# A change to a kernel

A Trainium2 kernel in raw Bass. Each change is traced through the code before it is run; then its result is given, and at the end why.

## The inputs

From the reference program:

~~~python
D_MODEL = 1024
BATCH = 1
SEQ = 512
DEPTH = 1
CHUNK = 64
HEAD_DIM = 64
D_A = 384
HEADS_A = D_A // HEAD_DIM
D_B = 256
HEADS_B = D_B // HEAD_DIM
D_C = 384
HEADS_C = D_C // HEAD_DIM
D_MIX = D_A + D_B + D_C
IN_COLS = 2 * D_A + 3 * D_B + 2 * D_C
CONV_A_WIDTH = 31
CONV_B_WIDTH = 3
SG_BLOCK = 128
PEER_HEADS = 8
D_KEY = 256
N_KEYS = 128
N_EXPERTS = N_KEYS * N_KEYS
TOPK = 16
PEER_BLOCK = 128
PLE_DIM = 256
EPS = 1e-6
D_MIX_2 = D_MODEL
SB_HEADS = 8
SB_HEAD_DIM = 64
SB_WIDTH = SB_HEADS * SB_HEAD_DIM
POOL_WINDOWS = (2, 4, 8, 16)
POOL_GROUPS = len(POOL_WINDOWS)
POOL_WIDTH = D_MIX_2 - SB_WIDTH
POOL_GROUP_DIM = POOL_WIDTH // POOL_GROUPS
IN_PROJ_COLS = 3 * SB_WIDTH + POOL_WIDTH
Q_BLOCK = 128
N_MEM = 256
MEM_HEADS = 4
MEM_HEAD_DIM = D_MODEL // MEM_HEADS
N_EXPERTS_2 = 32
TOP_K = 4
D_FF = D_MODEL
SWIGLU_LIMIT = 7.0
SWIGLU_ALPHA = 1.702
MOE_BLOCK = 128
RMS_EPS = 1e-5
_drawn_inputs = setup_inputs
def setup_inputs(seed=0):
    out = dict(first_inputs(seed))
    for name, value in second_inputs(seed + 1).items():
        if name != "x":
            out[name + "_2"] = value
    return out
def setup_inputs(seed=0):
    import zlib
    import numpy as np
    out = dict(_drawn_inputs(seed))
    spreads = {}
    factors = {'ln_c_b': 2.682,
     'g_mem_q_2': 2.695,
     'b_expert_in_2': 8.0,
     'b_expert_out_2': 8.0,
     'ln_a_b': 2.706,
     'g_ple': 2.695,
     'g_ffn': 3.083}
    for name, (base, spread) in spreads.items():
        noise = np.random.default_rng([zlib.crc32(name.encode()), seed]).standard_normal(out[name].shape)
        drawn = base * np.exp(spread * noise) if base else spread * noise
        out[name] = jnp.asarray(drawn.astype(out[name].dtype))
    for name, factor in factors.items():
        out[name] = (out[name] * factor).astype(out[name].dtype)
    return out
~~~

## The kernel

This version passes the check below. Parts that the changes do not touch are left out, as marked.

~~~python
from contextlib import ExitStack
from itertools import chain
import numpy as np
import concourse.bass as bass
from concourse import mybir
ALU = mybir.AluOpType
ACT = mybir.ActivationFunctionType
F32 = mybir.dt.float32
BF16 = mybir.dt.bfloat16
F16 = mybir.dt.float16
I32 = mybir.dt.int32
U32 = mybir.dt.uint32
AX = mybir.AxisListType.X
P = 128
S = 512
D = 1024
NT = S // P
# ... lines 18 to 20 left out
TA, TB, TC = D_A // P, D_B // P, D_C // P
# ... lines 22 to 25 left out
PH = 8
NK = 128
TOPK = 16
# ... lines 29 to 36 left out
NE = 32
EK = 4
FF = 1024
EPS1, EPS2 = 1e-6, 1e-5
CHUNK = 4096
NOVER = 29
NBO = 32
BATCH = 8
OVER_AT = NE * P
MAXO = (S - 64) // 64
def capacity(p):
    return 64 + 32 * (p < 16) + 32 * (p < 3) + 32 * (p == NE - 1)
LONG = (3, 4, 5, 0, 6, 7, 8, 1, 9, 10, 11, 2, 12, 13, 14)
ORDER = [NE - 1] + [p for i, p in enumerate(LONG) for p in (p, 16 + i)]
ORDER.insert(NE - 2, 15)
# ... lines 52 to 92 left out
        self.at = {label: start + i + 1 for i, label in enumerate(self.labels)}
# ... lines 94 to 97 left out
def build(nc, t, out):
    ctx = ExitStack()
    with ctx:
        def sb(name, shape, dt=F32):
            return ctx.enter_context(nc.sbuf_tensor(name, shape, dt))
        def sem(name):
            return ctx.enter_context(nc.semaphore(name))
        arena = sb("arena", [P, 9 * CHUNK])
        wring = [arena[:, i * CHUNK:(i + 1) * CHUNK] for i in range(4)]
        tok = arena[:, 4 * CHUNK:5 * CHUNK].rearrange("p (t d) -> p t d", t=NT)
        X = arena[:, 5 * CHUNK:9 * CHUNK]
# ... lines 109 to 113 left out
        grow = sb("grow", [P, D])
        stat = sb("stat", [P, 128])
        bank = ctx.enter_context(nc.psum_tensor("banks", [P, 8, NC], F32))
        def const(name, lo=0, hi=None):
            o, w = _C[name]
            return cst[:, o + lo:o + (w if hi is None else hi)]
        def param(name, lo=0, hi=None):
            o, w = _Q[name]
            return par[:, o + lo:o + (w if hi is None else hi)]
        ident = const("ident")
        xn_dram = nc.dram_tensor("ffn_rows", (S, D), F32).ap()
        moe_dram = nc.dram_tensor("moe_rows", (S, D), F32).ap()
        y_dram = nc.dram_tensor("expert_rows", (OVER_AT + NBO * 64, D), F32).ap()
        pe_done = sem("pe_done")
        dve_done = sem("dve_done")
        act_done = sem("act_done")
        pool_done = sem("pool_done")
        first_in = sem("first_in")
        param_in = sem("param_in")
        late_in = sem("late_in")
        rows_filled = sem("rows_filled")
        row_in = sem("row_in")
        chunk_in = [sem(f"chunk_in{i}") for i in range(4)]
        at = {"pe": 0, "dve": 0, "act": 0, "pool": 0, "late": 0, "row": 0}
        def steps(eng, labels):
            s = Steps(at[eng], labels)
            at[eng] = s.end()
            return s
# ... lines 142 to 149 left out
        nth = [place[0:i + 1].count(place[i]) for i in range(len(chunks))]
# ... lines 151 to 158 left out
        def over(x, n, p=P):
# ... lines 160 to 198 left out
            def add(self, eng, i, n):
                eng.wait_ge(pe_done, self.pe["p", i, n])
                hv = h[:, i, n * NC:(n + 1) * NC]
                nc.vector.tensor_tensor(hv, hv, bank[:, self.sums[i][n], :], ALU.add).then_inc(dve_done, 1)
# ... lines 203 to 214 left out
        def region(lo, n):
            return X[:, lo:lo + n]
# ... lines 217 to 236 left out
        VAL, GATE, BG, CG, XB, U = 0, TA, 2 * TA, 2 * TA + TB, 2 * TA + 2 * TB, 2 * TA + 3 * TB
# ... lines 238 to 240 left out
        ac = steps("act", [x for i in range(NT) for x in (("sq", i), ("sd", i))])
        pe = steps("pe", [("t", i, hf) for i in range(NT) for hf in range(2)])
        dvl = []
# ... lines 244 to 248 left out
        dv = steps("dve", dvl)
        with nc.Block() as block:
            @block.sync
            def _(sp):
                for i in range(NT):
                    sp.dma_start(h[:, i, :], t["x"][0][i * P:(i + 1) * P, :]).then_inc(x_in[i], 16)
                    if i == 0:
                        sp.dma_start(cst[:, :], t["consts"][:, :]).then_inc(first_in, 16)
                        sp.dma_start(par[:, :], t["params"][:, :]).then_inc(param_in, 16)
                load_chunk(sp, 0)
                load_chunk(sp, 1)
            @block.scalar
            def _(eng):
                for i in range(NT):
                    eng.wait_ge(x_in[i], 16)
                    nc.scalar.activation(tok[:, i, :], h[:, i, :], ACT.Square, accum_out=stat[:, i:i + 1]).then_inc(act_done, 1)
                    eng.wait_ge(act_done, ac["sq", i])
                    if i == 0:
                        eng.wait_ge(first_in, 16)
                    nc.scalar.activation(stat[:, 4 + i:5 + i], stat[:, i:i + 1], ACT.Sqrt, scale=1.0 / D,
                                         bias=const("eps", 0, 1)).then_inc(act_done, 1)
# ... lines 270 to 288 left out
            def _(eng):
                for i in range(NT):
                    eng.wait_ge(dve_done, dv["scale", i])
                    for hf in range(2):
                        for k in range(4):
                            kk = 4 * hf + k
                            mm = nc.tensor.transpose(bank[:, 2 * i + hf, k * P:(k + 1) * P], tok[:, i, kk * P:(kk + 1) * P], ident)
                        mm.then_inc(pe_done, 1)
# ... lines 297 to 303 left out
        VJ = 8 + NT - 1
        NJ = len(jobs)
# ... lines 306 to 311 left out
        dv = steps("dve", [("pad", c) for c in range(TA)] + [("glu", c) for c in range(TA)]
                   + [x for k in range(WA) for x in V_LN.get(k, []) + [("tap", k, c) for c in range(TA)]]
                   + [("am", 0), ("am", 1), ("ar", 0), ("as", 0), ("u1", 0), ("u2", 0)] + [("u1", 1, i) for i in range(TC)] + [("u2", 1)]
                   + [("ar", 1, 0), ("ar", 1, 1), ("as", 1, 0), ("ar", 1, 2), ("as", 1, 1), ("as", 1, 2)])
        ac = steps("act", [x for j in range(NJ) for x in [("z", j)] + (["vsq"] if j == VJ + 1 else [])
                           + (["vsd"] if j == VJ + 2 else [])] + [("asq", 0), ("asd", 0), ("asq", 1)]
                   + [("silu", 0, c) for c in range(TA)] + [("asd", 1, c) for c in range(TA)] + [("silu", 1, c) for c in range(TA)])
# ... lines 319 to 518 left out
        GK = PH * TOPK
        PAIR = 2
        HALF = P // 2
        BLOCK = P // 4
        HT = GK // 2
# ... lines 524 to 550 left out
        hot = region(o + 512, 2 * TOPK * TOPK)
# ... lines 552 to 599 left out
        for tt in range(NT):
# ... lines 601 to 670 left out
        for i, (pair, _, rest) in enumerate(Q_PAIRS):
# ... lines 672 to 733 left out
        row_at = at["row"]
        at["row"] += 32
        SCALE = (D // MH) ** -0.5
        W = 2 * P
        MU = KD * W
        TILES = [(0, 1), (2,), (3,)]
# ... lines 740 to 768 left out
        w_loaded = [sem(f"w_loaded{i}") for i in range(9)]
# ... lines 770 to 779 left out
        WS = [len(x) * P for x in TILES]
# ... lines 781 to 799 left out
        WIDTH = [[W, P], [P, P, P], [P, P, P, P]]
# ... lines 801 to 841 left out
        pel, acl, dvl, pol = [], [], [], []
# ... lines 843 to 1031 left out
        for tt in range(NT):
# ... lines 1033 to 1116 left out
        def mid_sp(sp):
# ... lines 1118 to 1130 left out
            for j, unit in enumerate(unit_order):
# ... lines 1132 to 1158 left out
                if unit == ("o2", LAST, 3):
                    fills = 0
                    any_rows = region(8192, 2 * D).rearrange("p (t d) -> p t d", t=2)
                    for i in range(OVER_AT, OVER_AT + NBO * 64, W):
                        sp.dma_start(y_dram[i:i + W, :].rearrange("(t p) d -> p t d", p=P), any_rows).then_inc(rows_filled, 16)
                        fills += 1
# ... lines 1165 to 1171 stand in the diff
                    sp.wait_ge(*when("pool", ("less", LAST, 3)))
                    router_loads(sp)
# ... lines 1174 to 1256 left out
        def early_pe(eng, s, mo=None):
# ... lines 1258 to 2230 left out
        R = region(o, NT * NE).rearrange("p (t e) -> p t e", t=NT)
        o += NT * NE
        rowhot_at = o
        rowhot = region(o, NT * EK * P // 2).bitcast(F16).rearrange("p (c r) -> p c r", c=NT * EK)
        o += NT * EK * P // 2
        poshot = region(o, NT * EK * NE // 2).bitcast(F16).rearrange("p (c b) -> p c b", c=NT * EK)
# ... lines 2237 to 2243 left out
        key, pos, cntf, cape, spare, nb2, bend2, bst2 = (region(o + i * NE, NE) for i in range(8))
        o += 8 * NE
        oge = region(o, NE * MAXO).rearrange("p (e j) -> p e j", e=NE)
        o += NE * MAXO
        NPAIR = NT * EK
        rsel, psel, caps, beyond, rowa, r2, r64, q2, b2sel, base1, base2, gap = (region(o + i * NPAIR, NPAIR) for i in range(12))
# ... lines 2250 to 2257 left out
        def small(lo, n, dt=F32, rows_=P):
            return extra[0:rows_, lo:lo + n] if dt == F32 else extra[0:rows_, lo:lo + n].bitcast(dt)
        gk = small(0, NPAIR)
        srow = small(16, NPAIR, I32)
        posf = small(32, NE)
        expert_at = small(64, NE, I32)
        slots = small(96, NE, I32)
# ... lines 2265 to 2272 stand in the diff
        xg = picked[:, 0:D]
        xT = work[:, 0:D].rearrange("p (k m) -> p k m", k=KD)
# ... lines 2275 to 2279 left out
        GB, UB, YB, HB, XB = (0, 2), (1, 3), (4, 3), (5, 0), 6
# ... lines 2281 to 2283 left out
        parts = [[(0, 64)] + ([(64, capacity(p) - 64)] if capacity(p) > 64 else []) for p in ORDER]
        pieces = [sum(nrows // 32 for x in parts[0:i] for _, nrows in x[1:]) for i in range(NE + 1)]
        seconds = [sum(len(x) - 1 for x in parts[0:i]) for i in range(NE + 1)]
        w_used = [sem(f"w_used{c}") for c in range(6)]
        rows_in = sem("rows_in")
        curs_ready = sem("curs_ready")
        pool_turn = sem("pool_turn")
        x_t = sem("x_t")
        x_e = sem("x_e")
        hot2_ready = sem("hot2_ready")
# ... lines 2294 to 2299 left out
        act_ok = [sem(f"act_ok{i}") for i in range(2)]
        h_t = [sem(f"h_t{i}") for i in range(2)]
        h_e = [sem(f"h_e{i}") for i in range(2)]
# ... lines 2303 to 2314 stand in the diff
            return 16 * ((6 * s + c) // 9 + 1)
        def after(eng, sem_, count):
            if not isinstance(count, int) or count > 0:
# ... lines 2318 to 2330 stand in the diff
            n = eng.value_load(live2[0:1, 0:1], min_val=0, max_val=NOVER)
            with eng.Fori(0, NBO // BATCH) as batch:
                with eng.If(batch * BATCH < n):
                    with eng.Fori(0, BATCH) as i:
# ... lines 2335 to 2340 left out
                    eng.nop()
            return n
# ... lines 2343 to 2349 stand in the diff
                        if s == 1:
                            sp.wait_ge(dve_done, dv["eati"])
                        e6 = sp.value_load(expert_at[0:1, p:p + 1], min_val=0, max_val=NE - 1) * 6
                    for c in ((0, 1, 3, 4, 2, 5) if s == 1 else range(6)):
# ... lines 2354 to 2360 left out
                        if i == 8:
                            sp.wait_ge(pe_done, pe["slots2"])
                            sp.wait_ge(dve_done, dv["gk"])
                        if i >= 9:
                            sp.wait_ge(w_used[(i - 9) % 6], (i - 9) // 6 + 1)
                        src = ew[c, :, :] if s == 0 else ew[bass.ds(e6 + c, 1), :, :].rearrange("o p n -> p (o n)")
                        sp.dma_start(slot(placed(s, c)), src).then_inc(w_loaded[placed(s, c)], 16)
# ... lines 2368 to 2397 stand in the diff
                    eng.sem_inc(pool_turn, 1)
# ... lines 2399 to 2405 stand in the diff
                for k in range(KD):
                    for tt in range(NT):
# ... lines 2408 to 2434 left out
                def transpose_rows(cap, i):
                    for k in range(4):
                        mm = nc.tensor.transpose(bank[:, XB + i, k * P:k * P + cap], xg[0:cap, (4 * i + k) * P:(4 * i + k + 1) * P],
                                                 ident[0:cap, 0:cap])
                    mm.then_inc(x_t, 1)
# ... lines 2440 to 2451 left out
                def out_of(i, nrows, c, w, ks=range(4)):
                    nj = 8 * nrows // P
                    hv = hT[i].rearrange("p (j m) -> p j m", j=4)
                    for k in ks:
                        kk = c % 2 * 4 + k
                        for tile, lo, width in tiles(nrows):
                            mm = nc.tensor.matmul(bank[tile, YB[i], 0:width], hv[:, kk % nj, kk // nj * nrows:(kk // nj + 1) * nrows],
                                                  w[:, k * D + lo:k * D + lo + width], start=kk == 0, stop=False, skip_group_check=True)
                    return mm
                def bias(b_, nrows, col, one_hot):
                    for tile, lo, width in tiles(nrows):
                        mm = nc.tensor.matmul(bank[tile, b_, 0:width], one_hot[:, 0:nrows], b3[:, col + lo:col + lo + width],
                                              start=False, stop=True, skip_group_check=True)
                    return mm
# ... lines 2466 to 2472 stand in the diff
                    last = len(parts[s]) - 1
                    eng.wait_ge(x_e, 2 * s + 2)
                    for c in range(4):
                        b_, col, done = ((GB, 0, gate_done), (UB, FF, up_done))[c // 2]
                        eng.wait_ge(w_loaded[placed(s, c)], loads(s, c))
# ... lines 2478 to 2489 left out
                        if s == 0 and c == 3:
                            eng.wait_ge(dve_done, dv["blkhot2"])
                            for c2 in range(NPAIR):
# ... lines 2493 to 2507 stand in the diff
                    after(eng, y_out[0], s)
                    eng.wait_ge(w_loaded[placed(s, 4)], loads(s, 4))
                    out_of(0, 64, 4, w[4], range(2))
                    eng.wait_ge(h_e[0], 2 * s + 2)
# ... lines 2512 to 2520 left out
                    if last == 0:
                        mm.then_inc(w_used[5], 1)
                    bias(YB[0], 64, 2 * FF, one_hot).then_inc(y_done[0], 1)
                    if last:
                        nrows = parts[s][1][1]
                        eng.wait_ge(h_e[1], pieces[s + 1])
# ... lines 2527 to 2557 stand in the diff
                nc.scalar.activation(tv[:, :, EK:2 * EK], tv[:, :, EK:2 * EK], ACT.Exp).then_inc(act_done, 1)
                def copy_rows(cap, count):
                    eng.wait_ge(x_t, count)
                    nc.scalar.activation(xT[:, 4:8, 0:cap], bank[:, XB + 1, :].rearrange("p (k m) -> p k m", k=4)[:, :, 0:cap],
                                         ACT.Copy).then_inc(x_e, 1)
                def sigmoid(i, nrows, nth):
                    width = D * nrows // P
                    eng.wait_ge(gate_ok[i], nth)
                    nc.scalar.activation(act_[i][:, 0:width], gsb_[i][:, 0:width], ACT.Sigmoid, scale=1.702).then_inc(sig_ok[i], 1)
                def copy_act(i, q, nth):
                    eng.wait_ge(h_t[i], nth)
                    nc.scalar.activation(piece(hT[i], q), piece(bank[:, HB[q], :], q), ACT.Copy).then_inc(h_e[i], 1)
                def store(i, nrows, nth, row):
                    width = D * nrows // P
                    eng.wait_ge(y_done[i], nth)
                    nc.scalar.activation(ysb[i][:, 0:width], bank[:, YB[i], 0:width], ACT.Copy).then_inc(y_out[i], 1)
                    eng.wait_ge(y_out[i], nth)
                    for n in range(P // nrows):
                        dst = y_dram[row:row + nrows, n * width:(n + 1) * width] if isinstance(row, int) else \
# ... lines 2577 to 2605 stand in the diff
                    ins.then_inc(dve_done, 1)
                def copy_rows(cap, count):
                    eng.wait_ge(x_t, count)
                    nc.vector.tensor_copy(xT[:, 0:4, 0:cap], bank[:, XB, :].rearrange("p (k m) -> p k m", k=4)[:, :, 0:cap])\
                      .then_inc(x_e, 1)
# ... lines 2611 to 2618 left out
                V(nc.vector.tensor_copy(tok16, over(const("tok"), NE)))
# ... lines 2620 to 2675 left out
                def capacities(out, p_, n):
# ... lines 2677 to 2681 left out
                    eng.wait_ge(dve_done, dv["cap3", n])
                    V(nc.vector.tensor_scalar(out, out, 32.0, 64.0, ALU.mult, ALU.add))
                    eng.wait_ge(dve_done, dv["cap4", n])
                eng.wait_ge(dve_done, dv["psel"])
# ... lines 2686 to 2691 stand in the diff
                V(nc.vector.tensor_tensor(poshot, line(const("iota", 0, NE), NPAIR, NE), over(psel, NE), ALU.is_equal))
                eng.wait_ge(dve_done, dv["poseq"])
                ph4 = poshot.rearrange("p (t k) b -> p t (k b)", t=NT)
                V(nc.vector.tensor_tensor(ph4, ph4, over(const("tok"), EK * NE), ALU.mult))
# ... lines 2696 to 2703 left out
                eng.wait_ge(dve_done, dv["oge"])
                V(nc.vector.tensor_reduce(nb2, oge, AX, ALU.add))
                eng.wait_ge(dve_done, dv["nb2"])
                V(nc.vector.tensor_tensor_scan(out=bend2, data0=const("ones", 0, NE), data1=nb2, initial=0.0, op0=ALU.mult, op1=ALU.add))
# ... lines 2708 to 2713 stand in the diff
                V(nc.vector.tensor_reduce(b2sel, per_pair(oh2), AX, ALU.add))
                V(nc.vector.tensor_tensor(r2, rsel, caps, ALU.subtract))
                eng.wait_ge(dve_done, dv["r2"])
# ... lines 2717 to 2730 left out
                V(nc.vector.tensor_tensor(bh4, bh4, over(const("tok"), EK * NBO), ALU.mult))
# ... lines 2732 to 2755 left out
                def clip_gate(i, nrows, nth):
                    width = D * nrows // P
                    eng.wait_ge(gate_done[i], nth)
                    nc.vector.tensor_scalar(gsb_[i][:, 0:width], bank[:, GB[i], 0:width], 7.0, None, ALU.min).then_inc(gate_ok[i], 1)
                def gated(i, nrows, nth):
                    width = D * nrows // P
                    eng.wait_ge(sig_ok[i], nth)
                    nc.vector.tensor_tensor(act_[i][:, 0:width], act_[i][:, 0:width], gsb_[i][:, 0:width], ALU.mult).then_inc(mul_ok[i], 1)
                def activate(i, pieces, nth, before_, stored_before):
                    eng.wait_ge(up_done[i], nth)
                    eng.wait_ge(mul_ok[i], nth)
                    after(eng, y_st[i], stored_before)
                    for q in range(pieces):
                        u, a = piece(usb[i], q), piece(act_[i], q)
# ... lines 2770 to 2777 stand in the diff
                    for i, (_, nrows) in enumerate(parts[s]):
                        gated(i, nrows, nth[i])
                    if s == 0:
                        eng.wait_ge(pe_done, pe["slots2"])
                        V(nc.vector.tensor_scalar(slots2[:, 0:NBO], bank[0:64, HB[0], 0:NBO], float(S), None, ALU.add))
# ... lines 2783 to 2855 stand in the diff
    a = np.asarray(a)
    a = a.reshape(tiles, P, -1)
    return np.ascontiguousarray(a.transpose(1, 0, 2)).reshape(P, -1)
def kernel(**inputs):
# ... lines 2860 to 2864 left out
    parts = {
# ... lines 2866 to 2898 left out
~~~

## The check

Each version is built for the chip and then run in the instruction-level simulator with its race detector on. The run must end, and the outputs must be finite and agree with the reference within bounds. A version can fail by a data race, a semaphore race, a deadlock, NaN or inf, wrong values, a read of memory that it has not written, or a refusal by the build. The simulator fills memory that was never written with NaN and refuses most reads of bytes that still belong to an earlier tile. The race detector takes semaphore waits and drains, with what follows from them, as order. Queue order serves between TensorE's matmuls and transposes, except in the row-tile case below; on another engine it does not order a compute instruction's write after an earlier compute instruction's read, whatever the distance. It also counts as data races, when nothing orders them, two engines on one PSUM bank and 32-partition quadrant, reads included; two matmuls from different row tiles of one tiling mode into one bank and quadrant; and two Pool instructions in which different Q7 cores both read or both write the same 16 partitions, the cores being counted from each operand's start partition. A wait on an engine's compute instruction covers its earlier compute instructions. Most reads of SBUF or PSUM bytes last written under another tensor's name are refused, padding included.

## Change 1, to the kernel above

~~~diff
--- before.py
+++ after.py
@@ -1165,7 +1165,8 @@
                     by_position = y_dram[0:OVER_AT, :].rearrange("(q r) d -> r q d", r=P)
                     for cap, positions in ((64, range(16, NE - 1)), (96, list(range(3, 16)) + [NE - 1])):
                         for q in positions:
-                            sp.dma_start(by_position[cap:P, q, :], any_rows[0:P - cap, q % 2, :]).then_inc(rows_filled, 16)
+                            filled_from = 0 if q == ORDER[-1] else cap
+                            sp.dma_start(by_position[filled_from:P, q, :], any_rows[0:P - filled_from, q % 2, :]).then_inc(rows_filled, 16)
                             fills += 1
                 if unit == ("mq", LAST, 3):
                     sp.wait_ge(*when("pe", ("ssum", LAST)))
@@ -2265,8 +2266,14 @@
         blk2f = small(128, NBO + 1)
         blk2 = small(161, NBO + 1, I32)
         slots2 = small(194, NBO + 1, I32, 64)
+        lastm, rowf, lpart, glast, gk_rest = (small(1664 + i * NPAIR, NPAIR) for i in range(5))
+        erow = small(1664 + 5 * NPAIR, NPAIR, I32)
+        lsum, gl = (small(1664 + 6 * NPAIR + i * NT, NT) for i in range(2))
+        lrow = small(1664 + 6 * NPAIR + 2 * NT, NT, I32)
+        any2 = small(1664 + 6 * NPAIR + 3 * NT, 1)
         hot = sb("hot", [3 * NE, NE], BF16)
         live2 = sb("live2", [P, 1], I32)
+        before_last = sb("before_last", [P, 1], I32)
         hot2 = sb("hot2", [3 * NE, 64], BF16)
         curs = sb("curs", [64, 1], I32)
         work = aT[:, :, :].rearrange("p k s -> p (k s)")
@@ -2303,12 +2310,22 @@
         y_done = [sem(f"y_done{i}") for i in range(2)]
         y_out = [sem(f"y_out{i}") for i in range(2)]
         y_st = [sem(f"y_st{i}") for i in range(2)]
-        all_stored = sem("all_stored")
-        all_loaded = sem("all_loaded")
         pe_turn = sem("pe_turn")
         def slot(i):
             return arena[:, i * CHUNK:(i + 1) * CHUNK]
         SLOTS = (0, 1, 2, 3, 4, 6, 7, 8, 5)
+        FINAL = NE - 1
+        LAST_AT = ORDER[FINAL]
+        NOWHERE = 2 * OVER_AT
+        Y_ROWS = OVER_AT + NBO * 64
+        assert capacity(LAST_AT) == 64
+        got = [slot(i)[:, j * D:(j + 1) * D] for i in (3, 6, 4) for j in range(4)]
+        late = [slot(7)[:, j * D:(j + 1) * D] for j in range(NT)]
+        result = [slot(8)[:, j * D:(j + 1) * D] for j in range(NT)]
+        NGOT = len(got)
+        got_in = [sem(f"got_in{j}") for j in range(NGOT)]
+        late_rows_in = [sem(f"late_rows_in{j}") for j in range(NT)]
+        out_stored = sem("out_stored")
         def placed(s, c):
             return SLOTS[(6 * s + c) % 9]
         def loads(s, c):
@@ -2318,13 +2335,20 @@
                 eng.wait_ge(sem_, count)
         dvl = ["ones16", "lt16", "tok16", "lgT", "lg"] + [("mx", i) for i in range(NT)] + [("ix", i) for i in range(NT)] + ["tf", "tsub"]
         dvl += [("oh", i) for i in range(NT)] + ["Mf", "M", "R", "first1", "first2", "firsthot", "key", "cntf", "above", "pos", "slots0", "eqp", "eqe", "eat", "eati", "hot"]
-        dvl += ["selr", "rsel", "selp", "psel", ("cap1", 0), ("cap2", 0), ("cap3", 0), ("cap4", 0), "beyond", "rowa", "rowhot", "poseq", "poshot"]
+        dvl += ["selr", "rsel", "selp", "psel", ("cap1", 0), ("cap2", 0), ("cap3", 0), ("cap4", 0), "beyond", "lastm", "rowa", "rowhot", "poseq", "poshot"]
         dvl += ["slots"]
-        dvl += [("cap1", 1), ("cap2", 1), ("cap3", 1), ("cap4", 1), "spare", "spare64", "oge", "nb2", "bend2", "bst2", "live2", "selb", "b2sel", "r2",
+        dvl += [("cap1", 1), ("cap2", 1), ("cap3", 1), ("cap4", 1), "spare", "spare64", "oge", "nb2", "bend2", "bst2", "live2", "any2", "turned2", "turn2", "selb", "b2sel", "r2",
                 "r64", "qge", "q2", "row2", "blk2s", "rowhot2", "blkeq", "blkhot2", "base1", "base2", "gap", "gap2", "frow", "srow",
-                "cmpb", "blk2f", "blk2m", "blk2", "esum", "erec", "gk", "slots2"]
+                "cmpb", "blk2f", "blk2m", "blk2", "esum", "erec", "gk", "slots2", "rowf", "erow", "lpart", "lsum", "lrow", "glast", "gk_rest", "gl"]
         dv = steps("dve", dvl)
         ac = steps("act", ["exp"])
+        EARLY_ADDS = 2
+        end_dv = steps("dve", [("add", tt, k) for tt in range(NT) for k in range(EK)]
+                       + [x for tt in range(NT) for x in [("last", tt)] + ([("rstd", tt - 1), ("scale", tt - 1)] if tt else [])]
+                       + [("rstd", NT - 1), ("scale", NT - 1)])
+        end_ac = steps("act", [x for tt in range(NT) for x in (("sq", tt), ("sd", tt))])
+        at["row"] += 16
+        row_at = at["row"]
         pe = steps("pe", ["lgT", "lg", "cnt", "rank", "slots0", "slots", "slots2"])
         ew = t["expert_w"]
         def each_extra(eng, body):
@@ -2343,7 +2367,7 @@
         with nc.Block() as block:
             @block.sync
             def _(sp):
-                for s, p in enumerate(ORDER):
+                for s, p in enumerate(ORDER[0:FINAL]):
                     if s == 0:
                         e6 = 0
                     else:
@@ -2368,30 +2392,41 @@
                 def body(b):
                     e6 = sp.value_load(blk2[0:1, bass.ds(b, 1)], min_val=0, max_val=NE - 1) * 6
                     for c in range(6):
-                        sp.wait_ge(w_used[c], b + NE)
-                        sp.dma_start(slot(placed(NE, c)), ew[bass.ds(e6 + c, 1), :, :].rearrange("o p n -> p (o n)"))\
-                          .then_inc(w_loaded[placed(NE, c)], 16)
-                n = each_extra(sp, body)
-                for i in range(3):
-                    sp.wait_ge(w_loaded[i], 16 * 22)
+                        sp.wait_ge(w_used[c], b + FINAL)
+                        sp.dma_start(slot(placed(FINAL, c)), ew[bass.ds(e6 + c, 1), :, :].rearrange("o p n -> p (o n)"))\
+                          .then_inc(w_loaded[placed(FINAL, c)], 16)
+                each_extra(sp, body)
+                used_before = sp.value_load(before_last[0:1, 0:1], min_val=1, max_val=FINAL + NOVER)
+                e6 = sp.value_load(expert_at[0:1, LAST_AT:LAST_AT + 1], min_val=0, max_val=NE - 1) * 6
                 for c in range(6):
-                    sp.wait_ge(w_loaded[placed(NE, c)], n * 16 + loads(NE, c) - 16)
-                    sp.sem_inc(all_loaded, 1)
+                    i = 6 * FINAL + c
+                    sp.wait_ge(w_used[(i - 9) % 6], (i - 9) // 6 + 1)
+                    sp.wait_ge(w_used[c], used_before)
+                    sp.dma_start(slot(placed(FINAL, c)), ew[bass.ds(e6 + c, 1), :, :].rearrange("o p n -> p (o n)"))\
+                      .then_inc(w_loaded[placed(FINAL, c)], 16)
+                sp.dma_start(grow[:, :], t["g_final_2"].rearrange("(o d) -> o d", o=1).to_broadcast([P, D]))\
+                  .then_inc(row_in, 16)
+                for tt in range(NT):
+                    sp.wait_ge(dve_done, end_dv["scale", tt])
+                    sp.dma_start(out[0, tt * P:(tt + 1) * P, :], result[tt]).then_inc(out_stored, 16)
+                sp.wait_ge(out_stored, 16 * NT)
             @block.gpsimd
             def _(eng):
                 eng.wait_ge(dve_done, dv["slots0"])
-                for s, p in enumerate(ORDER):
+                def rows_of(p):
+                    cap = capacity(p)
+                    eng.indirect_dma_start(xg[0:cap, :], None, moe_dram, bass.IndirectOffsetOnAxis(ap=slots[0:cap, p:p + 1], axis=0),
+                                           bounds_check=S - 1, oob_is_err=False)\
+                       .then_inc(rows_in, 16)
+                for s, p in enumerate(ORDER[0:FINAL]):
                     if s == 1:
                         eng.wait_ge(dve_done, dv["slots"])
                     if s:
                         eng.wait_ge(x_t, 2 * s)
-                    cap = capacity(p)
-                    eng.indirect_dma_start(xg[0:cap, :], None, moe_dram, bass.IndirectOffsetOnAxis(ap=slots[0:cap, p:p + 1], axis=0),
-                                           bounds_check=S - 1, oob_is_err=False)\
-                       .then_inc(rows_in, 16)
+                    rows_of(p)
                 eng.wait_ge(dve_done, dv["slots2"])
                 def body(b):
-                    eng.wait_ge(x_t, b * 2 + 2 * NE)
+                    eng.wait_ge(x_t, b * 2 + 2 * FINAL)
                     eng.sem_inc(pool_turn, 1)
                     eng.tensor_copy(curs[:, :], slots2[:, bass.ds(b, 1)]).then_inc(curs_ready, 1)
                     eng.wait_ge(curs_ready, b + 1)
@@ -2399,7 +2434,28 @@
                     eng.indirect_dma_start(xg[0:64, :], None, moe_dram, bass.IndirectOffsetOnAxis(ap=curs[:, :], axis=0),
                                            bounds_check=S - 1, oob_is_err=False)\
                        .then_inc(rows_in, 16)
-                each_extra(eng, body)
+                n = each_extra(eng, body)
+                eng.wait_ge(x_t, n * 2 + 2 * FINAL)
+                eng.sem_inc(pool_turn, 1)
+                rows_of(LAST_AT)
+                def rows_back(dst, index, sem_):
+                    eng.indirect_dma_start(dst, None, y_dram, bass.IndirectOffsetOnAxis(ap=index, axis=0),
+                                           bounds_check=Y_ROWS - 1, oob_is_err=False)\
+                       .then_inc(sem_, 16)
+                eng.wait_ge(dve_done, dv["gl"])
+                for c in range(3, 6):
+                    eng.wait_ge(w_used[c], FINAL)
+                eng.wait_ge(y_st[1], sum(16 * P // x[1][1] for x in parts if len(x) > 1))
+                eng.wait_ge(y_st[0], n * 32 + 32 * FINAL)
+                eng.sem_inc(pool_turn, 1)
+                for i in range(NPAIR):
+                    if i >= NGOT:
+                        eng.wait_ge(dve_done, end_dv["add", (i - NGOT) // EK, (i - NGOT) % EK])
+                    rows_back(got[i % NGOT], erow[:, i:i + 1], got_in[i % NGOT])
+                eng.wait_ge(y_st[0], n * 32 + (32 * FINAL + 32))
+                eng.sem_inc(pool_turn, 1)
+                for tt in range(NT):
+                    rows_back(late[tt], lrow[:, tt:tt + 1], late_rows_in[tt])
             @block.tensor
             def _(eng):
                 eng.wait_ge(late_in, r_at)
@@ -2466,7 +2522,7 @@
                 eng.wait_ge(rows_in, 16)
                 for i in range(2):
                     transpose_rows(capacity(ORDER[0]), i)
-                for s, p in enumerate(ORDER):
+                for s, p in enumerate(ORDER[0:FINAL]):
                     w = [slot(placed(s, c)) for c in range(6)]
                     one_hot = hot[:, p:p + 1].to_broadcast([3 * NE, 64])
                     nth = [s + 1, seconds[s] + 1]
@@ -2493,15 +2549,13 @@
                                 mm = nc.tensor.matmul(bank[0:64, 5, 0:NBO], rowhot2[:, c2, :], blkhot2[:, c2, :],
                                                       start=c2 == 0, stop=c2 == NPAIR - 1)
                             mm.then_inc(pe_done, 1)
-                    if s + 1 < NE:
-                        eng.wait_ge(rows_in, 16 * (s + 2))
-                        transpose_rows(capacity(ORDER[s + 1]), 0)
+                    eng.wait_ge(rows_in, 16 * (s + 2))
+                    transpose_rows(capacity(ORDER[s + 1]), 0)
                     if s == 0:
                         eng.wait_ge(dve_done, dv["slots2"])
                     eng.wait_ge(act_ok[0], 2 * s + 1)
                     transpose_act(0, 0)
-                    if s + 1 < NE:
-                        transpose_rows(capacity(ORDER[s + 1]), 1)
+                    transpose_rows(capacity(ORDER[s + 1]), 1)
                     eng.wait_ge(act_ok[0], 2 * s + 2)
                     transpose_act(0, 1)
                     eng.wait_ge(h_e[0], 2 * s + 1)
@@ -2527,31 +2581,40 @@
                         for c in range(4, 6):
                             out_of(1, nrows, c, w[c]).then_inc(w_used[c], 1)
                         bias(YB[1], nrows, 2 * FF, one_hot).then_inc(y_done[1], 1)
-                wx = [slot(placed(NE, c)) for c in range(6)]
-                def body(b):
-                    eng.wait_ge(rows_in, b * 16 + 16 * (NE + 1))
-                    eng.sem_inc(pe_turn, 1)
-                    for i in range(2):
-                        transpose_rows(64, i)
-                    eng.wait_ge(x_e, b * 2 + 2 * (NE + 1))
+                wx = [slot(placed(FINAL, c)) for c in range(6)]
+                def block_of_64(before, one_hot, ready, more):
+                    eng.wait_ge(x_e, before * 2 + (2 * FINAL + 2))
                     for c in range(4):
                         b_, col, done = ((GB, 0, gate_done), (UB, FF, up_done))[c // 2]
-                        eng.wait_ge(w_loaded[placed(NE, c)], b * 16 + loads(NE, c))
+                        eng.wait_ge(w_loaded[placed(FINAL, c)], before * 16 + loads(FINAL, c))
                         into(b_[0], 0, 64, c, wx[c]).then_inc(w_used[c], 1)
                         if c % 2:
-                            eng.wait_ge(hot2_ready, b + 1)
-                            bias(b_[0], 64, col, hot2).then_inc(done[0], 1)
-                    eng.wait_ge(act_ok[0], b * 2 + (2 * NE + 1))
+                            if ready is not None:
+                                eng.wait_ge(hot2_ready, ready)
+                            bias(b_[0], 64, col, one_hot).then_inc(done[0], 1)
+                    if more:
+                        eng.wait_ge(rows_in, before * 16 + 16 * (FINAL + 2))
+                        eng.sem_inc(pe_turn, 1)
+                        transpose_rows(64, 0)
+                    eng.wait_ge(act_ok[0], before * 2 + (2 * FINAL + 1))
                     transpose_act(0, 0)
-                    eng.wait_ge(act_ok[0], b * 2 + (2 * NE + 2))
+                    if more:
+                        transpose_rows(64, 1)
+                    eng.wait_ge(act_ok[0], before * 2 + (2 * FINAL + 2))
                     transpose_act(0, 1)
-                    eng.wait_ge(h_e[0], b * 2 + (2 * NE + 2))
-                    eng.wait_ge(y_out[0], b + NE)
-                    for c in range(4, 6):
-                        eng.wait_ge(w_loaded[placed(NE, c)], b * 16 + loads(NE, c))
-                        out_of(0, 64, c, wx[c]).then_inc(w_used[c], 1)
-                    bias(YB[0], 64, 2 * FF, hot2).then_inc(y_done[0], 1)
-                each_extra(eng, body)
+                    eng.wait_ge(h_e[0], before * 2 + (2 * FINAL + 1))
+                    eng.wait_ge(y_out[0], before + FINAL)
+                    eng.wait_ge(w_loaded[placed(FINAL, 4)], before * 16 + loads(FINAL, 4))
+                    out_of(0, 64, 4, wx[4], range(2))
+                    eng.wait_ge(h_e[0], before * 2 + (2 * FINAL + 2))
+                    out_of(0, 64, 4, wx[4], range(2, 4)).then_inc(w_used[4], 1)
+                    eng.wait_ge(w_loaded[placed(FINAL, 5)], before * 16 + loads(FINAL, 5))
+                    out_of(0, 64, 5, wx[5]).then_inc(w_used[5], 1)
+                    bias(YB[0], 64, 2 * FF, one_hot).then_inc(y_done[0], 1)
+                def body(b):
+                    block_of_64(b, hot2, b + 1, True)
+                n = each_extra(eng, body)
+                block_of_64(n, hot[:, LAST_AT:LAST_AT + 1].to_broadcast([3 * NE, 64]), None, False)
             @block.scalar
             def _(eng):
                 eng.wait_ge(dve_done, dv["tsub"])
@@ -2577,29 +2640,36 @@
                             y_dram[bass.ds(row, nrows), n * width:(n + 1) * width]
                         eng.dma_start(dst, ysb[i][n * nrows:(n + 1) * nrows, 0:width]).then_inc(y_st[i], 16)
                 copy_rows(capacity(ORDER[0]), 2)
-                for s, p in enumerate(ORDER):
+                for s, p in enumerate(ORDER[0:FINAL]):
                     nth = [s + 1, seconds[s] + 1]
                     for i, (_, nrows) in enumerate(parts[s]):
                         sigmoid(i, nrows, nth[i])
                     for q in range(2):
                         copy_act(0, q, 2 * s + q + 1)
-                    if s + 1 < NE:
-                        copy_rows(capacity(ORDER[s + 1]), 2 * (s + 2))
+                    copy_rows(capacity(ORDER[s + 1]), 2 * (s + 2))
                     if len(parts[s]) > 1:
                         for q in range(parts[s][1][1] // 32):
                             copy_act(1, q, pieces[s] + q + 1)
                     for i, (r0, nrows) in enumerate(parts[s]):
                         store(i, nrows, nth[i], p * P + r0)
+                def block_of_64(before, row, more):
+                    sigmoid(0, 64, before + (FINAL + 1))
+                    for q in range(2):
+                        copy_act(0, q, before * 2 + (2 * FINAL + q + 1))
+                    if more:
+                        copy_rows(64, before * 2 + 2 * (FINAL + 2))
+                    store(0, 64, before + (FINAL + 1), row)
                 def body(b):
-                    copy_rows(64, b * 2 + 2 * (NE + 1))
-                    sigmoid(0, 64, b + (NE + 1))
-                    for q in range(2):
-                        copy_act(0, q, b * 2 + (2 * NE + q + 1))
-                    store(0, 64, b + (NE + 1), b * 64 + OVER_AT)
+                    block_of_64(b, b * 64 + OVER_AT, True)
                 n = each_extra(eng, body)
-                eng.wait_ge(y_st[1], sum(16 * P // x[1][1] for x in parts if len(x) > 1))
-                eng.wait_ge(y_st[0], n * 32 + 32 * NE)
-                eng.sem_inc(all_stored, 1)
+                block_of_64(n, LAST_AT * P, False)
+                for tt in range(NT):
+                    eng.wait_ge(dve_done, end_dv["last", tt])
+                    nc.scalar.activation(result[tt], h[:, tt, :], ACT.Square, accum_out=stat[:, tt:tt + 1])\
+                      .then_inc(act_done, 1)
+                    eng.wait_ge(act_done, end_ac["sq", tt])
+                    nc.scalar.activation(stat[:, 4 + tt:5 + tt], stat[:, tt:tt + 1], ACT.Sqrt, scale=1.0 / D,
+                                         bias=const("eps", 1, 2)).then_inc(act_done, 1)
             @block.vector
             def _(eng):
                 def V(ins):
@@ -2686,6 +2756,7 @@
                 capacities(caps, psel, 0)
                 V(nc.vector.tensor_tensor(beyond, rsel, caps, ALU.is_ge))
                 eng.wait_ge(dve_done, dv["beyond"])
+                V(nc.vector.scalar_tensor_tensor(out=lastm, in0=psel, scalar=float(LAST_AT), in1=beyond, op0=ALU.is_equal, op1=ALU.is_gt))
                 V(nc.vector.scalar_tensor_tensor(out=rowa, in0=beyond, scalar=float(S), in1=rsel, op0=ALU.mult, op1=ALU.add))
                 eng.wait_ge(dve_done, dv["rowa"])
                 V(nc.vector.tensor_tensor(rowhot, line(const("iota"), NPAIR, P), over(rowa, P), ALU.is_equal))
@@ -2708,6 +2779,11 @@
                 eng.wait_ge(dve_done, dv["bend2"])
                 V(nc.vector.tensor_tensor(bst2, bend2, nb2, ALU.subtract))
                 V(nc.vector.tensor_copy(live2[:, :], bend2[:, NE - 1:NE]))
+                V(nc.vector.tensor_scalar(any2, bend2[:, NE - 1:NE], 0.5, FINAL - 1.0, ALU.is_gt, ALU.mult))
+                eng.wait_ge(dve_done, dv["any2"])
+                V(nc.vector.tensor_tensor(any2, any2, bend2[:, NE - 1:NE], ALU.add))
+                eng.wait_ge(dve_done, dv["turned2"])
+                V(nc.vector.tensor_scalar(before_last[:, :], any2, 1.0, None, ALU.add))
                 eng.wait_ge(dve_done, dv["bst2"])
                 V(nc.vector.tensor_tensor(oh2, oh, chosen(bst2.rearrange("p (t o e) -> p t o e", t=1, o=1)), ALU.mult))
                 eng.wait_ge(dve_done, dv["selb"])
@@ -2770,8 +2846,21 @@
                         nc.vector.tensor_scalar(u, piece(bank[:, UB[i], :], q), 7.0, -7.0, ALU.min, ALU.max).then_inc(up_ok[i], 1)
                         eng.wait_ge(up_ok[i], before_ + (q + 1))
                         nc.vector.scalar_tensor_tensor(out=a, in0=u, scalar=1.0, in1=a, op0=ALU.add, op1=ALU.mult).then_inc(act_ok[i], 1)
+                def last_picks():
+                    V(nc.vector.tensor_copy(rowf, srow[:, :]))
+                    eng.wait_ge(dve_done, dv["rowf"])
+                    V(nc.vector.scalar_tensor_tensor(out=erow, in0=lastm, scalar=float(NOWHERE), in1=rowf, op0=ALU.mult, op1=ALU.add))
+                    V(nc.vector.scalar_tensor_tensor(out=lpart, in0=rowf, scalar=-float(NOWHERE), in1=lastm, op0=ALU.add, op1=ALU.mult))
+                    eng.wait_ge(dve_done, dv["lpart"])
+                    V(nc.vector.tensor_reduce(lsum, lpart.rearrange("p (t k) -> p t k", t=NT), AX, ALU.add))
+                    eng.wait_ge(dve_done, dv["lsum"])
+                    V(nc.vector.tensor_scalar(lrow, lsum, float(NOWHERE), None, ALU.add))
+                    V(nc.vector.tensor_tensor(glast, gk[:, :], lastm, ALU.mult))
+                    eng.wait_ge(dve_done, dv["glast"])
+                    V(nc.vector.tensor_tensor(gk_rest, gk[:, :], glast, ALU.subtract))
+                    V(nc.vector.tensor_reduce(gl, glast.rearrange("p (t k) -> p t k", t=NT), AX, ALU.add))
                 stored = [0, 0]
-                for s, p in enumerate(ORDER):
+                for s, p in enumerate(ORDER[0:FINAL]):
                     nth = [s + 1, seconds[s] + 1]
                     for i, (_, nrows) in enumerate(parts[s]):
                         clip_gate(i, nrows, nth[i])
@@ -2783,73 +2872,50 @@
                     for i, (_, nrows) in enumerate(parts[s]):
                         activate(i, nrows // 32, nth[i], 2 * s if i == 0 else pieces[s], stored[i])
                         stored[i] += 16 * P // nrows
-                    if s + 1 < NE:
-                        copy_rows(capacity(ORDER[s + 1]), 2 * s + 3)
+                    copy_rows(capacity(ORDER[s + 1]), 2 * s + 3)
+                    if s == 1:
+                        last_picks()
                 def body(b):
-                    copy_rows(64, b * 2 + (2 * NE + 1))
-                    eng.wait_ge(y_done[0], b + NE)
+                    eng.wait_ge(y_done[0], b + FINAL)
                     nc.vector.tensor_scalar(hot2[:, :], cst[0:3 * NE, _C["emod"][0]:_C["emod"][0] + 64],
                                             blk2f[0:3 * NE, bass.ds(b, 1)], None, ALU.is_equal).then_inc(hot2_ready, 1)
-                    clip_gate(0, 64, b + (NE + 1))
-                    gated(0, 64, b + (NE + 1))
-                    activate(0, 2, b + (NE + 1), b * 2 + 2 * NE, b * 32 + 32 * NE)
-                each_extra(eng, body)
-        got = [region(j * D, D) for j in range(8)]
-        got_in = [sem(f"got_in{j}") for j in range(8)]
-        stored = sem("stored")
-        dv = steps("dve", [x for tt in range(NT) for x in [("add", tt, k) for k in range(EK)]
-                           + ([("rstd", tt - 1), ("scale", tt - 1)] if tt else [])] + [("rstd", NT - 1), ("scale", NT - 1)])
-        ac = steps("act", [x for tt in range(NT) for x in (("sq", tt), ("sd", tt))])
-        at["row"] += 16
-        row_at = at["row"]
-        with nc.Block() as block:
-            @block.gpsimd
-            def _(eng):
-                for n in range(NT * EK):
-                    tt, k = n // EK, n % EK
-                    if n >= 8:
-                        eng.wait_ge(dve_done, dv["add", tt - 8 // EK, k])
-                    eng.indirect_dma_start(got[n % 8], None, y_dram,
-                                           bass.IndirectOffsetOnAxis(ap=srow[:, n:n + 1], axis=0))\
-                       .then_inc(got_in[n % 8], 16)
-            @block.vector
-            def _(eng):
+                    clip_gate(0, 64, b + (FINAL + 1))
+                    gated(0, 64, b + (FINAL + 1))
+                    activate(0, 2, b + (FINAL + 1), b * 2 + 2 * FINAL, b * 32 + 32 * FINAL)
+                    copy_rows(64, b * 2 + (2 * FINAL + 3))
+                n = each_extra(eng, body)
+                def add(i):
+                    tt, k = i // EK, i % EK
+                    eng.wait_ge(got_in[i % NGOT], 16 * (i // NGOT + 1))
+                    if k:
+                        eng.wait_ge(dve_done, end_dv["add", tt, k - 1])
+                    nc.vector.scalar_tensor_tensor(out=h[:, tt, :], in0=got[i % NGOT], scalar=gk_rest[:, i:i + 1],
+                                                   in1=h[:, tt, :], op0=ALU.mult, op1=ALU.add).then_inc(dve_done, 1)
+                def add_last(tt):
+                    eng.wait_ge(late_rows_in[tt], 16)
+                    eng.wait_ge(dve_done, end_dv["add", tt, EK - 1])
+                    nc.vector.scalar_tensor_tensor(out=h[:, tt, :], in0=late[tt], scalar=gl[:, tt:tt + 1],
+                                                   in1=h[:, tt, :], op0=ALU.mult, op1=ALU.add).then_inc(dve_done, 1)
                 def scale(tt):
                     rstd = stat[:, 8 + tt:9 + tt]
-                    eng.wait_ge(act_done, ac["sd", tt])
+                    eng.wait_ge(act_done, end_ac["sd", tt])
                     nc.vector.reciprocal(rstd, stat[:, 4 + tt:5 + tt]).then_inc(dve_done, 1)
-                    eng.wait_ge(dve_done, dv["rstd", tt])
-                    nc.vector.scalar_tensor_tensor(out=tok[:, tt, :], in0=h[:, tt, :], scalar=rstd, in1=grow[:, :],
+                    eng.wait_ge(dve_done, end_dv["rstd", tt])
+                    nc.vector.scalar_tensor_tensor(out=result[tt], in0=h[:, tt, :], scalar=rstd, in1=grow[:, :],
                                                    op0=ALU.mult, op1=ALU.mult).then_inc(dve_done, 1)
+                clip_gate(0, 64, n + (FINAL + 1))
+                gated(0, 64, n + (FINAL + 1))
+                for i in range(EARLY_ADDS):
+                    add(i)
+                activate(0, 2, n + (FINAL + 1), n * 2 + 2 * FINAL, n * 32 + 32 * FINAL)
+                for i in range(EARLY_ADDS, NPAIR):
+                    add(i)
                 eng.wait_ge(row_in, row_at)
                 for tt in range(NT):
-                    for k in range(EK):
-                        n = tt * EK + k
-                        eng.wait_ge(got_in[n % 8], 16 * (n // 8 + 1))
-                        if k:
-                            eng.wait_ge(dve_done, dv["add", tt, k - 1])
-                        nc.vector.scalar_tensor_tensor(out=h[:, tt, :], in0=got[n % 8], scalar=gk[:, n:n + 1],
-                                                       in1=h[:, tt, :], op0=ALU.mult, op1=ALU.add).then_inc(dve_done, 1)
+                    add_last(tt)
                     if tt:
                         scale(tt - 1)
                 scale(NT - 1)
-            @block.scalar
-            def _(eng):
-                for tt in range(NT):
-                    eng.wait_ge(dve_done, dv["add", tt, EK - 1])
-                    nc.scalar.activation(tok[:, tt, :], h[:, tt, :], ACT.Square, accum_out=stat[:, tt:tt + 1])\
-                      .then_inc(act_done, 1)
-                    eng.wait_ge(act_done, ac["sq", tt])
-                    nc.scalar.activation(stat[:, 4 + tt:5 + tt], stat[:, tt:tt + 1], ACT.Sqrt, scale=1.0 / D,
-                                         bias=const("eps", 1, 2)).then_inc(act_done, 1)
-            @block.sync
-            def _(sp):
-                sp.dma_start(grow[:, :], t["g_final_2"].rearrange("(o d) -> o d", o=1).to_broadcast([P, D]))\
-                  .then_inc(row_in, 16)
-                for tt in range(NT):
-                    sp.wait_ge(dve_done, dv["scale", tt])
-                    sp.dma_start(out[0, tt * P:(tt + 1) * P, :], tok[:, tt, :]).then_inc(stored, 16)
-                sp.wait_ge(stored, 16 * NT)
 _RAW = ["x", "w_in", "ln_c_g", "ln_c_b", "w_out", "g_ffn", "w_q", "g_final", "mem_2", "w_pool_2", "g_ffn_2", "w_router_2",
         "b_router_2", "g_final_2"]
 def _channels(a, tiles):
~~~

### Trace

1. The diff, hunk by hunk.
   - Fills: position `ORDER[-1]` is filled from row 0 of `y_dram`.
   - Scratch: `lastm, rowf, lpart, glast, gk_rest, erow, lsum, gl, lrow, any2` at columns 1664 and up of `extra`; new `before_last`.
   - Names: `all_stored` and `all_loaded` go. `FINAL`, `got` (slots 3, 6, 4), `late` (slot 7), `result` (slot 8) and their semaphores come.
   - Labels: `lastm`, `any2`, `turned2`, `turn2`, nine at the tail region, then `end_dv` and `end_ac`.
   - SP: 31 experts, the extras, the last expert's weights, `grow`, the output stores.
   - Pool: 31 gathers, extras, the last gather, 16 `rows_back`, 4 late ones.
   - PE, ACT, DVE: loops cut to 31; on PE and ACT a shared `block_of_64`; on ACT and DVE the closing block merged in.

2. Order and slots. `ORDER` is 31, then 3, 16, 4, 17, …, 14, 30, with 15 inserted at index 30. So `ORDER[30]` = 15, `LAST_AT` = 30 and `capacity(30)` = 64; the assert holds. `placed(31, c)` uses (186+c)%9 = 6, 7, 8, 0, 1, 2, giving slots 7, 8, 5, 0, 1, 2. Expert s=30 uses (180+c)%9 = 0..5, giving slots 0, 1, 2, 3, 4, 6. Slots 3, 4, 6 are therefore idle after s=30, chunks 3, 4, 5.

3. Are the `got` writes ordered after the last reads of those slots? Pool waits `w_used[c]` at 31 for c = 3..5. Uses s=0..30 make 31, so each wait means s=30 has used its chunk. Extras and the last block touch only 7, 8, 5, 0, 1, 2. Closed by `eng.wait_ge(w_used[c], FINAL)`.

4. Weight loads. Extra b waits `w_used[c]` at b+31. Slot 7 at b=0 was last used by s=29, chunk 3, earlier in PE order than s=30 chunk 0; slot 0 by s=30 chunk 0, earlier than chunk 3. For the last expert i = 186..191 gives waits on chunks 3, 4, 5 at 30 and 0, 1, 2 at 31. With n extras `any2` is 30+n, so `before_last` is 31+n; with n=0 it is 1, already met, and the (i-9) waits do the work. With n=29 it is 60, equal to `FINAL + NOVER`. Is `before_last` written before SP reads it? SP has passed `sp.wait_ge(dve_done, dv["gk"])` at i=8, and `turn2` precedes `gk`. `expert_at` is covered by the `eati` wait at s=1.

5. DVE labels against code. After `beyond` comes `lastm`, then `rowa`. After `live2` come `any2`, the add, `before_last`, then `selb`; that is `any2, turned2, turn2, selb`. `last_picks` issues `rowf, erow, lpart, lsum, lrow, glast, gk_rest, gl`, after `slots2` of s=0. All match. Each same-engine read has a wait, which the Trainium skill's Vector page requires: `rowf`, `lpart`, `lsum`, `glast`, `any2`, `turned2`. `lastm` is covered by the later `rowf` wait.

6. Is the arithmetic exact? `lastm` is 1 where `psel` is 30 and `beyond` is 0. `NOWHERE` is 8192 and `Y_ROWS` is 4096+2048 = 6144. A last pick gets `erow` ≥ 8192, out of bounds and skipped. `lsum` is rowf-8192 for a token with such a pick and 0 otherwise, so `lrow` is rowf or 8192. A token picks an expert once, so the sum has at most one term. Integers are below 2^24. Skipped rows leave finite weights or earlier rows in `got` and `late`, multiplied by 0 in `gk_rest` or `gl`. Those bytes belong to `arena`, the same tensor.

7. Do `last_picks` operands survive slot 5 being overwritten by chunk i=8? `srow`, `gk` and the new names are in `extra`, and `psel` and `bend2` are read before `gk`, which gates i=8. Whether columns 1664..1772 of `extra` are free stands in left-out lines (its width and neighbours); nothing printed contradicts it.

8. Gather and transpose counts. Pool's 31 gathers give `rows_in` = 496. At s=30 PE waits 16*32 = 512, met by extra 0 or by `rows_of(LAST_AT)`; both have 64 rows. Pool waits `x_t` at 2b+62, which is what indexes 0..30 give. PE in extra b waits 16b+16*33, the gather after its own. DVE's `copy_rows` count is 2b+65 and ACT's is 2b+66, the two halves of index 32+b. `x_e` is waited at 2b+64. With n=0 the last block waits 64, supplied by the s=30 copies.

9. Does the loop body cycle? DVE waits `y_done[0]` at b+31, writes `hot2`, then waits `gate_done`; PE waits `hot2_ready` b+1 only after its first matmuls. PE waits `act_ok` 2b+63 and 2b+64 from `activate`, which needs only `up_done`, `mul_ok` and old stores. The `h_e` waits 2b+63 and 2b+64 follow from ACT's `copy_act`. ACT's `copy_rows` needs PE's second row transpose, issued before the second `act_ok` wait, but ACT takes `copy_act` q=1 before it. That needs only DVE's second piece and PE's `transpose_act(0, 1)`, so nothing waits round.

10. PSUM banks. Gate bank 0 is also `HB[1]`; the next block's gate matmul waits `x_e`, whose ACT half follows `copy_act` on ACT. Row transposes go to banks 6 and 7, read by copies already counted. Output bank 4 waits `y_out` at before+31. The last block does not use bank 3. No conflict arises.

11. The tail on DVE puts `add(0)` and `add(1)` before the last `activate`. Can that deadlock? They wait `got_in[0]` and `got_in[1]`. Pool's gathers for them need `gl`, `w_used`, `y_st[1]` and `y_st[0]` at 32n+992, all from earlier blocks. Gather 12 waits add 0, 13 waits add 1, 14 waits add 2, which follows `activate`. Late gathers wait 32n+1024, the last store's two DMAs. No cycle. `got_in[0]` at i=12 is waited at 32, correct.

12. End labels: 16 adds; last 0; last 1, rstd 0, scale 0; and so on. The code issues `add_last(tt)` then `scale(tt-1)`, matching. `late` overwrites slot 7 after the last store, hence after all PE reads. `result` in slot 8 is first written by ACT after `end_dv["last", tt]`. DVE rewrites it after `end_ac["sd", tt]`, and SP stores after `scale`. Rows of `h` chain through `dve_done`.

13. Can the early gathers race with the last store in DRAM? ACT writes rows 3840..3903 of `y_dram`, while `rows_back` may run at the same time with source `y_dram`. The rows indexed exclude 3840..3903, since those picks carry 8192 added. So the bytes do not overlap. A detector that counted the whole source would object. For order the printed code settles only that the touched bytes are disjoint.

14. Fills before stores: the fill wait is left out, but extra rows already have the same fill-then-store pattern. The count follows `fills`, which is unchanged.

15. Weighing: counts, labels, slots and banks agree through n=0 and n=29. The riskiest new access is the gather of `y_dram` beside the last store; `erow` with `NOWHERE` and `y_st[0]` at 32n+992 keep its bytes apart and ordered. The leftover doubts are a whole-tensor reading of that gather, which would be a data race, and the width of `extra`. The forecast is a pass.

Verdict before the run: it passes the check (chance of passing: 60 in 100).

### Result

The version failed with a data race.

~~~text
RaceCondition: Single-core race (core 0)
WRITE(expert_rows) without proper synchronization with prior op READ(expert_rows) that updates got_in2 to 16, but this WRITE only waited on got_in2 >= 0. Both are SDMA packets (numbered per (queue, engine) ring, over the whole run, in the order their producers registered them): prior is packet #546 on SWDGE queue 0 (qPoolDynamic) engine 0; current is packets on HWDGE queue of Activation (qActDynamicHW) engines 0,1,2,3,4,5,6,7,8,9,10,11,12,13,14,15 (#130 on engine 0): different DMA queues, and nothing but a waited semaphore orders packets across queues. Remedy: wait the earlier DMA's semaphore  [cut]
Prior Instruction I-16794 :  PL DMACopy out=[dt.float32@arena_set+14336:[[36864, 128], [1, 1024]]] in=[dt.float32@expert_rows_set:[[1024, 6144], [1, 1024]], dt.int32@extra_set+1746:[[2560, 128], [1, 1]], R[Pool_val_6143_16792]] queue=qPoolDynamic mode=Copy oob_is_err=False cce_op=AluOpType.bypass single_packet=False ant_dge_precooked=False  update:S[got_in2]+=16
Current Instruction I-22074 : ACT DMACopy wait:S[y_out0]>=R[Activation_tmp_22057] out=[dt.float32@expert_rows_set+3932160:[[1024, 64], [1, 512]]] in=[dt.float32@aT_set+1536:[[4096, 64], [1, 512]]] queue=qActDynamicHW mode=Copy oob_is_err=True cce_op=AluOpType.bypass single_packet=False ant_dge_precooked=False  update:S[y_st0]+=16
~~~

## Trying a fix

Step 13 names this pair: the prior is I-16794 (`got_in2`), a gather whose source operand is `y_dram`, 6144 rows. Current I-22074 is the last store, at 3932160 / 1024 = row 3840. Nothing orders them; a separate tensor for the last store keeps the early gathers early. The message is cut.

~~~diff
--- before.py
+++ after.py
@@ -125,4 +125,5 @@
         moe_dram = nc.dram_tensor("moe_rows", (S, D), F32).ap()
         y_dram = nc.dram_tensor("expert_rows", (OVER_AT + NBO * 64, D), F32).ap()
+        last_dram = nc.dram_tensor("last_expert_rows", (P, D), F32).ap()
         pe_done = sem("pe_done")
         dve_done = sem("dve_done")
@@ -1163,4 +1164,6 @@
                         sp.dma_start(y_dram[i:i + W, :].rearrange("(t p) d -> p t d", p=P), any_rows).then_inc(rows_filled, 16)
                         fills += 1
+                    sp.dma_start(last_dram[64:P, :], any_rows[0:P - 64, 0, :]).then_inc(rows_filled, 16)
+                    fills += 1
                     by_position = y_dram[0:OVER_AT, :].rearrange("(q r) d -> r q d", r=P)
                     for cap, positions in ((64, range(16, NE - 1)), (96, list(range(3, 16)) + [NE - 1])):
@@ -2439,7 +2442,7 @@
                 eng.sem_inc(pool_turn, 1)
                 rows_of(LAST_AT)
-                def rows_back(dst, index, sem_):
-                    eng.indirect_dma_start(dst, None, y_dram, bass.IndirectOffsetOnAxis(ap=index, axis=0),
-                                           bounds_check=Y_ROWS - 1, oob_is_err=False)\
+                def rows_back(dst, index, sem_, table, nrows):
+                    eng.indirect_dma_start(dst, None, table, bass.IndirectOffsetOnAxis(ap=index, axis=0),
+                                           bounds_check=nrows - 1, oob_is_err=False)\
                        .then_inc(sem_, 16)
                 eng.wait_ge(dve_done, dv["gl"])
@@ -2452,9 +2455,9 @@
                     if i >= NGOT:
                         eng.wait_ge(dve_done, end_dv["add", (i - NGOT) // EK, (i - NGOT) % EK])
-                    rows_back(got[i % NGOT], erow[:, i:i + 1], got_in[i % NGOT])
+                    rows_back(got[i % NGOT], erow[:, i:i + 1], got_in[i % NGOT], y_dram, Y_ROWS)
                 eng.wait_ge(y_st[0], n * 32 + (32 * FINAL + 32))
                 eng.sem_inc(pool_turn, 1)
                 for tt in range(NT):
-                    rows_back(late[tt], lrow[:, tt:tt + 1], late_rows_in[tt])
+                    rows_back(late[tt], lrow[:, tt:tt + 1], late_rows_in[tt], last_dram, P)
             @block.tensor
             def _(eng):
@@ -2631,5 +2634,5 @@
                     eng.wait_ge(h_t[i], nth)
                     nc.scalar.activation(piece(hT[i], q), piece(bank[:, HB[q], :], q), ACT.Copy).then_inc(h_e[i], 1)
-                def store(i, nrows, nth, row):
+                def store(i, nrows, nth, row, table=y_dram):
                     width = D * nrows // P
                     eng.wait_ge(y_done[i], nth)
@@ -2637,6 +2640,6 @@
                     eng.wait_ge(y_out[i], nth)
                     for n in range(P // nrows):
-                        dst = y_dram[row:row + nrows, n * width:(n + 1) * width] if isinstance(row, int) else \
-                            y_dram[bass.ds(row, nrows), n * width:(n + 1) * width]
+                        dst = table[row:row + nrows, n * width:(n + 1) * width] if isinstance(row, int) else \
+                            table[bass.ds(row, nrows), n * width:(n + 1) * width]
                         eng.dma_start(dst, ysb[i][n * nrows:(n + 1) * nrows, 0:width]).then_inc(y_st[i], 16)
                 copy_rows(capacity(ORDER[0]), 2)
@@ -2659,9 +2662,9 @@
                     if more:
                         copy_rows(64, before * 2 + 2 * (FINAL + 2))
-                    store(0, 64, before + (FINAL + 1), row)
+                    store(0, 64, before + (FINAL + 1), row, y_dram if more else last_dram)
                 def body(b):
                     block_of_64(b, b * 64 + OVER_AT, True)
                 n = each_extra(eng, body)
-                block_of_64(n, LAST_AT * P, False)
+                block_of_64(n, 0, False)
                 for tt in range(NT):
                     eng.wait_ge(dve_done, end_dv["last", tt])
@@ -2855,5 +2858,5 @@
                     V(nc.vector.tensor_reduce(lsum, lpart.rearrange("p (t k) -> p t k", t=NT), AX, ALU.add))
                     eng.wait_ge(dve_done, dv["lsum"])
-                    V(nc.vector.tensor_scalar(lrow, lsum, float(NOWHERE), None, ALU.add))
+                    V(nc.vector.tensor_scalar(lrow, lsum, float(NOWHERE - LAST_AT * P), None, ALU.add))
                     V(nc.vector.tensor_tensor(glast, gk[:, :], lastm, ALU.mult))
                     eng.wait_ge(dve_done, dv["glast"])
~~~

The early gathers read `y_dram`, the last store writes `last_dram`, and the late gathers wait for both halves of it. `lrow` is 0..63 for a last pick and 4352 otherwise, past the bound 127. Rows 64..127 are filled, and `fills` rises by one; the wait on it likely uses that count. The remaining risk is a fault in the tail that the race hid, since the run stopped at the last store. A pass is more likely than not. Chance of passing: 77 in 100.

The patched version gave wrong values.

~~~text
output 0 (1, 512, 1024): relative error 6.159e-02 (under 2e-2 is asked for); farthest at (0, 312, 16): 2.419311761856079 for 0.621782660484314
~~~

### A second try, on top of the first

The first fault is gone: the stores and gathers of I-22074 now end, and wrong values that the race hid show. Counts, slots and banks of the last block recount correctly. `lastm` is different from its neighbours: it is written at columns 1664..1679 of `extra` before `rowhot2` and `blkhot2` exist, but read only in `last_picks` at s=1. Step 7 could not see who else holds those columns. A later DVE write there likely wipes it without a race; last picks then fetch filler rows of position 30 with full weight, which fits an error of 6.159e-02 confined to few tokens. The other scratch is made inside `last_picks`. The repair makes the mask there too: `srow` already tells it, since only last picks have rows 3840..3903.

~~~diff
--- before.py
+++ after.py
@@ -2339,9 +2339,9 @@
         dvl = ["ones16", "lt16", "tok16", "lgT", "lg"] + [("mx", i) for i in range(NT)] + [("ix", i) for i in range(NT)] + ["tf", "tsub"]
         dvl += [("oh", i) for i in range(NT)] + ["Mf", "M", "R", "first1", "first2", "firsthot", "key", "cntf", "above", "pos", "slots0", "eqp", "eqe", "eat", "eati", "hot"]
-        dvl += ["selr", "rsel", "selp", "psel", ("cap1", 0), ("cap2", 0), ("cap3", 0), ("cap4", 0), "beyond", "lastm", "rowa", "rowhot", "poseq", "poshot"]
+        dvl += ["selr", "rsel", "selp", "psel", ("cap1", 0), ("cap2", 0), ("cap3", 0), ("cap4", 0), "beyond", "rowa", "rowhot", "poseq", "poshot"]
         dvl += ["slots"]
         dvl += [("cap1", 1), ("cap2", 1), ("cap3", 1), ("cap4", 1), "spare", "spare64", "oge", "nb2", "bend2", "bst2", "live2", "any2", "turned2", "turn2", "selb", "b2sel", "r2",
                 "r64", "qge", "q2", "row2", "blk2s", "rowhot2", "blkeq", "blkhot2", "base1", "base2", "gap", "gap2", "frow", "srow",
-                "cmpb", "blk2f", "blk2m", "blk2", "esum", "erec", "gk", "slots2", "rowf", "erow", "lpart", "lsum", "lrow", "glast", "gk_rest", "gl"]
+                "cmpb", "blk2f", "blk2m", "blk2", "esum", "erec", "gk", "slots2", "rowf", "from_last", "lastm", "erow", "lpart", "lsum", "lrow", "glast", "gk_rest", "gl"]
         dv = steps("dve", dvl)
         ac = steps("act", ["exp"])
@@ -2760,5 +2760,4 @@
                 V(nc.vector.tensor_tensor(beyond, rsel, caps, ALU.is_ge))
                 eng.wait_ge(dve_done, dv["beyond"])
-                V(nc.vector.scalar_tensor_tensor(out=lastm, in0=psel, scalar=float(LAST_AT), in1=beyond, op0=ALU.is_equal, op1=ALU.is_gt))
                 V(nc.vector.scalar_tensor_tensor(out=rowa, in0=beyond, scalar=float(S), in1=rsel, op0=ALU.mult, op1=ALU.add))
                 eng.wait_ge(dve_done, dv["rowa"])
@@ -2853,4 +2852,8 @@
                     V(nc.vector.tensor_copy(rowf, srow[:, :]))
                     eng.wait_ge(dve_done, dv["rowf"])
+                    V(nc.vector.tensor_scalar(lpart, rowf, float(LAST_AT * P), None, ALU.is_ge))
+                    eng.wait_ge(dve_done, dv["from_last"])
+                    V(nc.vector.scalar_tensor_tensor(out=lastm, in0=rowf, scalar=float(LAST_AT * P + 64), in1=lpart, op0=ALU.is_lt, op1=ALU.mult))
+                    eng.wait_ge(dve_done, dv["lastm"])
                     V(nc.vector.scalar_tensor_tensor(out=erow, in0=lastm, scalar=float(NOWHERE), in1=rowf, op0=ALU.mult, op1=ALU.add))
                     V(nc.vector.scalar_tensor_tensor(out=lpart, in0=rowf, scalar=-float(NOWHERE), in1=lastm, op0=ALU.add, op1=ALU.mult))
~~~

The mask is written and read inside `last_picks`, so nothing early can wipe it. Labels balance: one goes before `rowa`, two come after `rowf`, in the order of issue, and each read has its wait. Position 31 starts at row 3968 and the extras at 4096, so the mask takes no other pick. The cause rests on left-out lines; if another writer in `extra` or another fault spoils the values, the run fails again. Chance of passing: 50 in 100.

The patched version passed the check.

The run confirms both repairs together; the patched version was not run on a chip. Early gathers and adds stay, and no order is added between the early gathers and the last store; one fill is added. That something overwrote `lastm` is a guess at left-out lines. "stores and gathers of I-22074": it is one store DMA. "confined to few tokens": the message does not say. "The other scratch is made inside `last_picks`": `any2` is not, but it is written and last read within three neighbouring instructions, so it needs no move.

## Why change 1 failed

The deciding rule comes from the message: the gather and the last store are on different DMA queues, and nothing but a waited semaphore orders packets across queues. Gathers 0 and 1 escaped only because `EARLY_ADDS = 2` makes DVE wait for them before the last `activate`. Before the change, the gathers stood in a later Block, after ACT had waited for every count of `y_st`.

Behind the race likely stands the fault that the separate tensor left in place. The rule there is that scratch must keep its value from its write to its last read. `lastm` was made right after `beyond`, and was read only at s=1. Making it from `srow` inside `last_picks`, with nothing else changed, turned wrong values into a pass. That fits columns written over in between, likely by left-out DVE lines, but the run does not name the writer. Waits on one engine's own writes would hide such a clobber from the race detector.

As meant, the early gathers and the last store share no row: last picks have `erow` ≥ 8192, beyond `bounds_check`, and weight 0 in `gk_rest`. That holds only while `lastm` is right. With the mask wiped, as it likely was here, an early gather can name rows 3840..3903 while the last store writes them. The separate tensor alone then quiets the check; it is the repaired mask that mends the values.

The trace in hindsight. Step 13 found the exact pair and then closed it: "the touched bytes are disjoint". Its claim that the indexed rows exclude 3840..3903 rests on `lastm` keeping its value until `last_picks`, which it likely did not.

The printed code held a hint. `filled_from = 0 if q == ORDER[-1] else cap` fills rows that no early index selects while `lastm` is right. Step 11 had the rest: the only gathers waited for before `activate` are 0 and 1.

Step 15 is wrong that `y_st[0]` at 32n+992 keeps the read ordered with the last store; it orders the stores before it and leaves the last one free.

Step 5 settled that `lastm` has a wait, which shows that the write has ended and not that the value survives until `last_picks`. Step 7 left open whether columns 1664 and up are free and went on with "nothing printed contradicts it". The patched version passes once the mask is made where it is read. Step 1 counts nine labels at the tail where there are eight, as step 5 lists. It also names row 0 of `y_dram`, where the fill starts at row 0 of the position, which is row 3840 of `y_dram`.

To carry over. When an indirect gather is moved ahead of a store into its source tensor and its indices can name the stored rows, see that each gather's completion is waited for, directly or through other waits, before that store, or give the store a tensor of its own; where the index values are to keep the rows apart, check that the mask behind them still holds when it is read. For new scratch in a shared tensor, check its whole life from write to last read, not only the wait on its write.
